# A change to a kernel

A Trainium2 kernel in raw Bass. Each change is traced through the code before it is run; then its result is given, and at the end why.

## The inputs

From the reference program:

~~~python
D_MODEL = 1024
BATCH = 1
SEQ = 1024
DEPTH = 2
CHUNK = 64
EPS = 1e-6
NEG = -1e30
N_EVEN = (DEPTH + 1) // 2
N_ODD = DEPTH // 2
SSD_HEADS = 16
SSD_HEAD_DIM = 64
SSD_INNER = SSD_HEADS * SSD_HEAD_DIM
SSD_GROUPS = 2
SSD_HPG = SSD_HEADS // SSD_GROUPS
SSD_STATE = 128
SSD_GN = SSD_GROUPS * SSD_STATE
SSD_XBC = SSD_INNER + 2 * SSD_GN
SSD_CONV = 4
ML_HEADS = 4
ML_QK_DIM = 128
ML_V_DIM = 256
ML_QK = ML_HEADS * ML_QK_DIM
ML_INNER = ML_HEADS * ML_V_DIM
ML_CONV = 4
DA_HEADS = 8
DA_QK_DIM = 64
DA_V_DIM = 2 * DA_QK_DIM
DA_QK = DA_HEADS * 2 * DA_QK_DIM
DA_INNER = DA_HEADS * DA_V_DIM
Q_BLOCK = 128
ALIBI_SLOPES = tuple(2.0 ** (-8.0 * (h + 1) / DA_HEADS) for h in range(DA_HEADS))
AB_SIZES = (SSD_INNER, SSD_XBC, SSD_HEADS, ML_INNER, ML_QK, ML_QK, ML_INNER, ML_HEADS, ML_HEADS, ML_INNER)
AB_SPLITS = tuple(int(s) for s in np.cumsum(AB_SIZES)[:-1])
AB_COLS = int(sum(AB_SIZES))
AB_OUT = SSD_INNER + ML_INNER
C_COLS = int(sum(C_SIZES))
~~~

The reference program's inputs, by name, type and shape:

~~~text
x: float32 [1, 1024, 1024]
ab_norm_g: float32 [1, 1024]
ab_w_in: float32 [1, 1024, 6680]
ab_ssd_conv_w: float32 [1, 4, 1536]
ab_ssd_conv_b: float32 [1, 1536]
ab_dt_bias: float32 [1, 16]
ab_a_log: float32 [1, 16]
ab_d_skip: float32 [1, 16]
ab_ssd_norm_g: float32 [1, 1024]
ab_ml_conv_w: float32 [1, 4, 1024]
ab_ml_conv_b: float32 [1, 1024]
ab_i_bias: float32 [1, 4]
ab_f_bias: float32 [1, 4]
ab_ml_norm_g: float32 [1, 1024]
ab_w_out: float32 [1, 2048, 1024]
c_norm_g: float32 [1, 1024]
c_w_in: float32 [1, 1024, 4096]
c_lam_q1: float32 [1, 64]
c_lam_k1: float32 [1, 64]
c_lam_q2: float32 [1, 64]
c_lam_k2: float32 [1, 64]
c_subln_g: float32 [1, 128]
c_w_out: float32 [1, 1024, 1024]
final_norm_g: float32 [1024]
~~~

## The kernel

This version passes the check below. Parts that the changes do not touch are left out, as marked.

~~~python
from contextlib import ExitStack
import numpy as np
import concourse.bass as bass
from concourse import mybir
F32 = mybir.dt.float32
F32R = mybir.dt.float32r
BF16 = mybir.dt.bfloat16
ALU = mybir.AluOpType
ACT = mybir.ActivationFunctionType
AX = mybir.AxisListType
P = 128
SEQ = 1024
D = 1024
TILES = SEQ // P
KT = D // P
BLK = 512
EPS = 1e-6
MASKED = -1e30
SSD_HEADS, SSD_DIM, SSD_STATE, SSD_GROUPS = 16, 64, 128, 2
SSD_INNER = SSD_HEADS * SSD_DIM
SSD_XBC = SSD_INNER + 2 * SSD_GROUPS * SSD_STATE
ML_HEADS, ML_QK, ML_V = 4, 128, 256
ML_INNER = ML_HEADS * ML_V
CONV = 4
GATES = SSD_HEADS + 2 * ML_HEADS
DECAYS = SSD_HEADS + ML_HEADS
# ... lines 27 to 55 left out
    def sb(self, name, shape, dt=F32):
        return self.ctx.enter_context(self.nc.sbuf_tensor(f"{self.tag}_{name}", shape, dt))
    def ps(self, name, shape, dt=F32):
# ... lines 59 to 71 left out
                     pattern=[[-1, P]], channel_multiplier=1).then_inc(sem, 1)
PRODUCTS = {"1": ("B11", "11"), "2": ("B21", "12"), "3": ("B22", "s4"), "4": ("T4", "22"), "5": ("T1", "s1"),
            "6": ("T2", "s2"), "7": ("T3", "s3")}
ORDER = "1267543"
FIRST = (("B11", "11"), ("B21", "12"), ("B12", "11"), ("B22", "12"), ("B11", "s1"), ("D21", "22"), ("B12", "s1"), ("T3", "22"))
SLOTS = 3
T_DT, T_DA, T_EACS, T_NACS, T_U, T_EMT = 0, 16, 32, 48, 64, 68
T_SEL, T_ALL = 72, 76
def projection_ab(nc, keep, x, w_in, rows, feat_cols, feat_out, tok_blocks, tok_out, vectors):
    nrows = sum(r.shape[0] for r in rows)
    nf, nt = len(feat_cols), len(tok_blocks)
    nb = nf + nt
    HB, HK = BLK // 2, KT // 2
    kinds = "".join("f" * (n < nf) + "t" * (n < nt) for n in range(max(nf, nt)))
    number = [kinds[:n].count(kinds[n]) for n in range(nb)]
    tokens_upto = [kinds[:n].count("t") for n in range(nb)]
    after = lambda n, kind: n > 0 and kinds[n - 1] == kind
# ... lines 89 to 94 left out
    with ExitStack() as ctx:
# ... lines 96 to 101 left out
        b11, b12, b21, t2 = (m.sb(n, [P, HK, HB]) for n in ("b11", "b12", "b21", "t2"))
        b22 = [m.sb(f"b22{i}", [P, HK, HB]) for i in (0, 1)]
        out_raw = m.sb("out_raw", [P, 4, GAPS + SEQ])
        c_acc = [m.sb(f"c_acc{i}", [P, SEQ]) for i in (0, 1)]
        p1 = m.sb("p1", [P, 2, BLK])
        h_f = [m.sb(f"h_f{i}", [P, KT, P]) for i in (0, 1)]
        s1_f = [m.sb(f"s1_f{i}", [P, HK, P]) for i in (0, 1)]
# ... lines 109 to 115 stand in the diff
        x_in = [p1[:, :, :].rearrange("p a n -> p (a n)"), c_acc[0][:, :], c_acc[1][:, :],
                b22[1][:, :, :].rearrange("p a n -> p (a n)")]
        row_in = s1_f[0][:, 0, :]
# ... lines 119 to 124 stand in the diff
        g_st = [h_f[0][0:GATES, 4 * i:4 * i + 4, :].rearrange("p a b -> p (a b)") for i in (0, 1)]
        flat = lambda t: t[:, :, :].rearrange("p a b -> p (a b)")
        area_a, area_b, area_c, area_d = flat(h_f[1]), flat(s1_f[0]), flat(s1_f[1]), flat(h_f[0])
        per_gate = lambda a, o, w: a[:, o:o + TILES * w].rearrange("p (c g) -> p c g", g=w)
        raw = per_gate(area_a, 0, GATES)
        arg, narg, e, sg, s2 = (per_gate(area_a, 192 + 160 * i, DECAYS) for i in range(5))
        q, sp_, xg = (per_gate(area_b, 160 * i, DECAYS) for i in range(3))
# ... lines 132 to 137 stand in the diff
        table, g_rows = keep["table"], keep["rows"]
        pair = lambda s: [(bank[2 * j], bank[2 * j + 1]) for j in (s // 2 if s < F0 else (s - F0) % 4,)][0]
        t_bank = [[bank[4], bank[5]], [bank[6], bank[7]]]
        g_bank = [bank[6], bank[5]]
# ... lines 142 to 145 left out
        names = """rows_in x_landed0 x_landed1 x_landed2 x_landed3 b11_in b12_in b21_in b22_in0 b22_in1 g_landed ident_ok zeroed
                   rows_T cols_ok squared mean_ok rstd_ok diag_ok x_T d_h d_sum a_hi d_low
                   a_whi l_wlo d_sumw full a_p1 a_first d_out a_out a_tap tapped conv_ok silu_ok c_stored0 c_stored1
                   g_diff g_split g_split_lo g_full g_staged vec_in g_pe g_step g_exp
                   t_stored0 t_stored1 t_stored2 t_stored3 t_stored4 t_stored5 t_stored6 t_stored7""".split()
        S = {n: m.sem(n) for n in names}
        filled = lambda n, p, b: 2 * seq(n, p) + b + 1
        outs = lambda n, e, b: 14 * (n - 1) + 2 * e + b + 1
        C11, U2, U3, C22, U4, C21, C12 = range(7)
        LAST_READ = {"2": C11, "6": U2, "7": U3, "5": U4, "4": C21, "3": C12}
# ... lines 156 to 163 stand in the diff
        def _(sp):
            def load_x(t):
                if t >= XIN:
# ... lines 167 to 253 left out
        def _(gp):
            identity(gp, ident, S["ident_ok"], 2)
            gp.memset(keep["half"][:, :], -0.5).then_inc(S["zeroed"], 1)
            gp.memset(out_raw[:, :, 0:GAPS], 0.0).then_inc(S["zeroed"], 1)
            gp.memset(tri[:, :], 1.0).then_inc(S["zeroed"], 1)
# ... lines 259 to 261 left out
            def scale_of(t):
                r = rstd[:, t:t + 1]
                gp.wait_ge(S["squared"], t + 1)
                gp.tensor_scalar(r, sumsq[:, t:t + 1], 1.0 / D, EPS, ALU.mult, ALU.add).then_inc(S["mean_ok"], 1)
                gp.wait_ge(S["mean_ok"], t + 1)
                gp.tensor_tensor(r, r, half, ALU.pow).then_inc(S["rstd_ok"], 1)
# ... lines 268 to 273 left out
            def low_weights(s):
                n, p = step_at(s)
                gp.wait_ge(S["a_whi"], s + 1)
                gp.tensor_tensor(w_lo[s % SLOTS][:, :, :], operand(n, split_of(n, p))[:, :, :],
                                 w_hi[s % SLOTS][:, :, :].bitcast(F32), ALU.subtract).then_inc(S["l_wlo"], 1)
# ... lines 279 to 299 left out
        def _(act):
# ... lines 301 to 310 left out
            def high_late(t):
# ... lines 312 to 314 left out
                nc.scalar.copy(A["22"][0][:, :, ts], h_f[t % 2][:, HK:KT, :]).then_inc(S["a_hi"], 1)
# ... lines 316 to 347 left out
            def first_tap(n, f):
# ... lines 349 to 358 left out
                nc.scalar.activation(c_acc[f % 2][:, :], out_raw[:, f, 0:SEQ], ACT.Identity, scale=cols[:, i + KT:i + KT + 1],
                                     bias=cols[:, i + KT + CONV * FEAT_T:i + KT + CONV * FEAT_T + 1]).then_inc(S["a_tap"], 1)
# ... lines 361 to 369 left out
            def keep_gates(s):
                act.wait_ge(S["g_full"], s + 1)
                act.wait_ge(S["d_low"], 8 + 5 * 3)
                nc.scalar.copy(g_st[s], g_bank[s][0:GATES, :]).then_inc(S["g_staged"], 1)
# ... lines 374 to 407 left out
            def gate_exps(n):
                if n == 3:
                    act.wait_ge(S["g_step"], 5)
                    nc.scalar.activation(a_neg, vec_bc[:, GATES:], ACT.Exp).then_inc(S["g_exp"], 1)
                    nc.scalar.activation(e, narg, ACT.Exp).then_inc(S["g_exp"], 1)
                if n == 7:
                    act.wait_ge(S["g_step"], 23)
# ... lines 415 to 421 stand in the diff
                gate_exps(n)
                for k, p in enumerate(ORDER):
                    s = seq(n, p)
# ... lines 425 to 442 left out
        def _(dve):
# ... lines 444 to 463 left out
            def sums_of_tile(t):
# ... lines 465 to 470 left out
                dve.tensor_tensor(s1_f[t % 2][:, :, :], h21, h22, ALU.add).then_inc(S["d_sum"], 1)
                dve.wait_ge(S["d_sum"], 4 * u + 1)
                dve.tensor_tensor(h21, raw_11[:, :, ts], h21, ALU.subtract).then_inc(S["d_sum"], 1)
                dve.wait_ge(S["d_sum"], 4 * u + 2)
                dve.tensor_tensor(raw_11[:, :, ts], s1_f[t % 2][:, :, :], raw_11[:, :, ts], ALU.subtract).then_inc(S["d_sum"], 1)
                dve.wait_ge(S["d_sum"], 4 * u + 3)
                dve.tensor_tensor(raw_12[:, :, ts], raw_12[:, :, ts], raw_11[:, :, ts], ALU.subtract).then_inc(S["d_sum"], 1)
# ... lines 478 to 486 left out
            def sum_weights(n, o):
# ... lines 488 to 512 left out
                dve.tensor_tensor(into[:, :, :], x0[:, :, :], x1[:, :, :], ALU.subtract).then_inc(S["d_sumw"], 1)
            def quarters(n, e):
                p = "2675543"[e]
                for b in (0, 1):
# ... lines 517 to 536 left out
                    if e == C21:
                        dve.tensor_tensor(into, src, acc, ALU.subtract).then_inc(S["d_out"], 1)
                    else:
                        dve.tensor_tensor(into, acc, src, ALU.add).then_inc(S["d_out"], 1)
            def conv(n, f):
                i = 4 * number[n] + f
                acc = c_acc[f % 2][:, :]
                raw = lambda j: out_raw[:, f, j:j + SEQ]
# ... lines 545 to 551 left out
            steps = [0]
            def chain(ins):
                steps[0] += 1
                ins.then_inc(S["g_step"], 1)
                dve.wait_ge(S["g_step"], steps[0])
            fg = slice(SSD_HEADS, DECAYS)
            g_ps = {g: pair(st)[0] for st, g in borrowed.items()}
            arrived = lambda g: dve.wait_ge(S["g_pe"], 1 + list(G_FREE).index(g))
            def gate_inputs():
                arrived("raw")
                chain(dve.tensor_copy(vec_bc, g_ps["raw"][:, 256:256 + GATES + SSD_HEADS]))
                chain(dve.tensor_tensor(raw, g_ps["raw"][:, 0:TILES * GATES].rearrange("p (c g) -> p c g", g=GATES),
                                        mid(vec_bc[:, 0:GATES], TILES), ALU.add))
                chain(dve.tensor_copy(arg[:, :, 0:SSD_HEADS], raw[:, :, 0:SSD_HEADS]))
                chain(dve.tensor_scalar(arg[:, :, fg], raw[:, :, SSD_HEADS + ML_HEADS:GATES], -1.0, None, ALU.mult))
                chain(dve.scalar_tensor_tensor(out=narg, in0=arg, scalar=-1.0, in1=arg, op0=ALU.mult, op1=ALU.min))
                chain(dve.tensor_copy(table[:, :, T_SEL:T_SEL + ML_HEADS],
                                      ident[:, 0:CH].rearrange("p (c h) -> p c h", h=ML_HEADS)))
            def softplus():
                dve.wait_ge(S["g_exp"], 2)
                chain(dve.tensor_scalar(q, e, 2.0, None, ALU.add))
                chain(dve.reciprocal(sg, q))
                chain(dve.tensor_tensor(sg, sg, e, ALU.mult))
                chain(dve.tensor_tensor(s2, sg, sg, ALU.mult))
                chain(dve.tensor_scalar(q, s2, 1.0 / 15, None, ALU.mult))
                for k in (13, 11, 9, 7, 5, 3):
                    chain(dve.scalar_tensor_tensor(out=q, in0=q, scalar=1.0 / k, in1=s2, op0=ALU.add, op1=ALU.mult))
                chain(dve.scalar_tensor_tensor(out=q, in0=q, scalar=1.0, in1=sg, op0=ALU.add, op1=ALU.mult))
# ... lines 580 to 584 left out
                assert steps[0] == G_NEEDS["sums"]
            def gate_sums():
                arrived("sums")
                chain(dve.tensor_copy(sg, g_ps["sums"][:, 0:TILES * DECAYS].rearrange("p (c h) -> p c h", h=DECAYS)))
                chain(dve.tensor_scalar(table[:, :, T_NACS:T_NACS + SSD_HEADS], sg[:, :, 0:SSD_HEADS], -1.0, None, ALU.mult))
                per_head = lambda t: t.rearrange("p (c h) -> p c h", h=ML_HEADS)
                chain(dve.tensor_tensor(per_head(u_tok), raw[:, :, SSD_HEADS:SSD_HEADS + ML_HEADS], sg[:, :, fg], ALU.subtract))
# ... lines 592 to 602 stand in the diff
                chain(dve.memset(m_prev_row, 0.0))
                chain(dve.tensor_copy(last_row, g_ps["ends"][0:1, 0:2 * CH]))
                assert steps[0] == G_FREE["ends"]
                by_head = lambda t, h: t.rearrange("p (c h) -> p h c", h=ML_HEADS)[:, h, :]
                for h in range(ML_HEADS):
                    chain(dve.tensor_tensor_scan(by_head(m_prev_row[:, ML_HEADS:], h), by_head(last_row[:, 0:CH], h),
# ... lines 609 to 622 left out
            dve.tensor_copy(cols[:, :], bank[3][:, 0:nrows]).then_inc(S["cols_ok"], 1)
            dve.wait_ge(S["cols_ok"], 1)
# ... lines 625 to 637 left out
            dve.tensor_tensor(g_raw[:, KT:, :], g_raw[:, HK:KT, :], g_raw[:, 0:HK, :], ALU.subtract).then_inc(S["g_diff"], 1)
            dve.wait_ge(S["g_diff"], 1)
            dve.tensor_copy(g_hi[:, :, :], g_raw[:, :, :]).then_inc(S["g_split"], 1)
            dve.wait_ge(S["g_split"], 1)
            dve.tensor_tensor(g_lo[:, :, :], g_raw[:, :, :], g_hi[:, :, :].bitcast(F32), ALU.subtract).then_inc(S["g_split_lo"], 1)
# ... lines 643 to 675 left out
        def _(pe):
            def transpose_tile(t):
                pe.wait_ge(S["diag_ok"], t + 1)
                if t == 1:
                    pe.wait_ge(S["cols_ok"], 1)
# ... lines 681 to 688 left out
            def product(n, p):
# ... lines 690 to 702 left out
                for b in (0, 1):
                    if F0 <= s < F0 + 4:
                        pe.wait_ge(S["a_first"], 2 * (s - F0) + b + 1)
                    if s >= F0 + 4:
# ... lines 707 to 711 left out
                        if b == 0 and s in borrowed:
                            pe.wait_ge(S["g_step"], G_FREE[borrowed[s]])
# ... lines 714 to 743 left out
            def gate_products(s, g):
# ... lines 745 to 747 left out
                if G_NEEDS[g]:
                    pe.wait_ge(S["g_step"], G_NEEDS[g])
                if g == "raw":
# ... lines 751 to 753 left out
                    pe.matmul(out[:, 256:256 + GATES + SSD_HEADS], ones_row, vec, start=True, stop=True)
                    for c in range(TILES):
                        mm = pe.transpose(out[:, c * GATES:(c + 1) * GATES], g_st[c // 4][:, (c % 4) * P:(c % 4 + 1) * P],
                                          ident[0:GATES, 0:GATES])
                elif g == "sums":
# ... lines 759 to 765 stand in the diff
                elif g == "starts":
                    mm = pe.transpose(out[0:CH, 0:1], m_prev_row[:, 0:CH], ident[0:1, 0:1])
                else:
                    pe.wait_ge(S["g_exp"], 5)
                    mm = pe.transpose(out[:, 0:CH], e_r, ident[0:CH, 0:CH])
                mm.then_inc(S["g_pe"], 1)
            transpose_tile(0)
            pe.wait_ge(S["rows_in"], 16 * len(rows))
            pe.wait_ge(S["ident_ok"], 2)
            pe.transpose(bank[3][:, 0:nrows], row_in[0:nrows, :], ident[0:nrows, 0:nrows]).then_inc(S["rows_T"], 1)
# ... lines 776 to 787 left out
def load_chunk(sp, chunk, feat, tok, n, par):
    t = bass.ds(n * P, P)
    landed = chunk["landed"][par]
    sp.dma_start(chunk["fe"][par][:, :, :], feat[:, :, t].rearrange("f p t -> p f t")).then_inc(landed, 16)
    sp.dma_start(chunk["gz"][par][:, :, :], tok[t, 0:3 * D].rearrange("p (k n) -> p k n", k=3)).then_inc(landed, 16)
# ... lines 793 to 799 left out
def scan_chunks(nc, keep, yT, feat, tok, chunk, w_out, w_ahead, load_consts):
# ... lines 801 to 803 left out
    with ExitStack() as ctx:
# ... lines 805 to 808 left out
        CH = TILES * ML_HEADS
# ... lines 810 to 814 left out
        b_tok = m.sb("b_tok", [P, SSD_GROUPS, SSD_STATE])
# ... lines 816 to 831 left out
        ssq = m.sb("ssq", [P, 6])
        rms = m.sb("rms", [P, 6])
        d_bc = m.sb("d_bc", [P, SSD_HEADS])
# ... lines 835 to 842 stand in the diff
                   d_meanm d_meany
                   l_xdt l_xe l_xd l_yd l_yz l_sdec l_rstdm l_rstdy""".split()
        S = {n: m.sem(n) for n in names}
# ... lines 846 to 865 left out
        def _(pe):
            pe.wait_ge(S["masks_ok"], 4)
            pe.wait_ge(S["const_in"], 16 * 3)
            pe.transpose(ps[:, 7, 0:AB_OUT_T], row_in[:, :], ident[0:AB_OUT_T, 0:AB_OUT_T]).then_inc(S["cols_T"], 1)
# ... lines 870 to 890 stand in the diff
                for k in range(8):
                    mm = pe.transpose(ps[:, k // 4, (k % 4) * P:(k % 4 + 1) * P], f[:, XS + k, :], ident[:, :])
                mm.then_inc(S["p_xT"], 1)
                pe.wait_ge(S["d_state"], n * 2)
                for k in range(2):
                    pe.transpose(ps[:, 3, k * P:(k + 1) * P], f[:, BT + k, :], ident[:, :])
# ... lines 897 to 903 stand in the diff
                for k in range(4):
                    pe.matmul(ps[:, 6, k * P:(k + 1) * P], g[0:CH, T_SEL + k:T_SEL + k + 1].broadcast_to([CH, P]), g_rows[0:CH, 0, :],
# ... lines 906 to 912 stand in the diff
                pe.wait_ge(S["a_dec"], n * 4 + 3)
                for k in range(4):
                    mm = pe.matmul(ps[:, 4, k * P:(k + 1) * P], f[:, KTL + k, :], f[:, QT + k, :], start=True, stop=True)
# ... lines 916 to 925 left out
            def outputs(n, par, prior):
                f = fe[par]
                pe.wait_ge(S["d_st"], n + 1)
                pe.wait_ge(S["d_qs"], n + 1)
                pe.wait_ge(S["d_cdec"], n + 1)
                pe.wait_ge(S["a_wm"], n + 1)
                pe.wait_ge(S["d_cmem"], n * 4)
                pe.wait_ge(S["a_dec"], n * 4 + 4)
                for h in range(ML_HEADS):
                    pe.matmul(ps[:, 4 + h, 0:VW], st[:, h, :], va[par][:, h, :], start=True, stop=False)
                    mm = pe.matmul(ps[:, 4 + h, 0:VW], qs[:, h, :], cmem[:, h, :], start=False, stop=True)
                    mm.then_inc(S["p_num"], 1)
                if behind_first(n):
                    turn(n - 1, 1)
                pe.wait_ge(S["d_kg"], n + 1)
                pe.wait_ge(S["d_btok"], n + 1)
                pe.wait_ge(S["d_wt"], n * 2 + 2)
                pe.wait_ge(S["d_state"], n * 2)
                for k in range(2):
                    mm = pe.matmul(ps[:, 2 + k, :], f[:, CT + k, :], state[:, k * 512:(k + 1) * 512], start=True, stop=True)
                    mm.then_inc(S["p_yoff"], 1)
                pe.wait_ge(S["l_xdt"], n + 1)
                pe.wait_ge(S["d_xtok"], n * 2 + 2)
                pe.wait_ge(S["d_yT"], n * 4)
                for h in range(SSD_HEADS):
                    mm = pe.matmul(ps[:, h // HG, (h % HG) * SSD_DIM:(h % HG + 1) * SSD_DIM], wt[:, h, :],
                                   xdt[:, h * SSD_DIM:(h + 1) * SSD_DIM], start=True, stop=True)
                    if h % HG == HG - 1:
                        mm.then_inc(S["p_ydiag"], 1)
                for h in range(ML_HEADS):
                    pe.wait_ge(S["d_h"], n * 4 + (h + 1))
                    mm = pe.matmul(ps[:, 4 + h, 0:VW], kg[:, h, :], va[par][:, h, :], start=True, stop=True)
                mm.then_inc(S["p_cmem"], 1)
                pe.wait_ge(S["l_xe"], n + 1)
                pe.wait_ge(S["d_t1"], n * 2 + 2)
                for k in range(2):
                    mm = pe.matmul(ps[:, 2 + k, :], b_tok[:, k, :], xe[:, k * 512:(k + 1) * 512], start=True, stop=True)
                mm.then_inc(S["p_state"], 1)
            weights(0, 0, 0)
            pe.wait_ge(S["zero_ok"], 2)
            pe.wait_ge(S["v_ones"], 2)
# ... lines 967 to 977 left out
        def _(act):
            def decays(n, first):
                if first:
                    act.wait_ge(S["g_ok"], n + 1)
                    act.wait_ge(S["d_wt"], n * 2)
                    act.wait_ge(S["d_eend"], n + 0)
                    act.wait_ge(S["l_xe"], n + 0)
                for q in (0, 1) if first else (2, 3):
                    act.wait_ge(S["p_acs"], n * 4 + (q + 1))
                    for k in range(4):
                        h = 4 * q + k
                        a = nc.scalar.activation(dec[:, h, :], ps[:, 4 + q % 2, k * P:(k + 1) * P], ACT.Exp,
                                                 bias=g[:, T_NACS + h:T_NACS + h + 1])
                    a.then_inc(S["a_dec"], 1)
# ... lines 992 to 1035 left out
        def _(gp):
            gp.memset(ident_bf[:, :], 0.0).then_inc(S["masks_ok"], 1)
            gp.memset(later[:, :], 0.0).then_inc(S["masks_ok"], 1)
            gp.wait_ge(S["masks_ok"], 2)
            gp.affine_select(out=ident_bf[:, :], in_=ident_bf[:, :], compare_op=ALU.not_equal, fill=1.0, base=0,
                             pattern=[[-1, P]], channel_multiplier=1).then_inc(S["masks_ok"], 1)
            gp.affine_select(out=later[:, :], in_=later[:, :], compare_op=ALU.is_ge, fill=MASKED,
                             base=0, pattern=[[1, P]], channel_multiplier=-1).then_inc(S["masks_ok"], 1)
            for v in va:
                gp.memset(v[:, :, ML_V:VW], 1.0).then_inc(S["v_ones"], 1)
            gp.memset(state[:, :], 0.0).then_inc(S["zero_ok"], 1)
            gp.memset(cmem[:, :, :], 0.0).then_inc(S["zero_ok"], 1)
            gp.wait_ge(S["zero_ok"], 2)
            gp.wait_ge(S["drow_ok"], 1)
            def body(n, par, prior):
                gp.wait_ge(S["d_xtok"], n * 2 + 2)
                gp.wait_ge(S["g_ok"], n + 1)
# ... lines 1053 to 1057 left out
                gp.tensor_tensor(hd(xe[:, :]), hd(xdt[:, :]),
                                 dec[:, :, P - 1:P].broadcast_to([P, SSD_HEADS, SSD_DIM]), ALU.mult).then_inc(S["l_xe"], 1)
# ... lines 1060 to 1065 left out
                gp.tensor_tensor(y[:, 0:D], y[:, 0:D], x_tok[:, :], ALU.add).then_inc(S["l_yd"], 1)
                gp.wait_ge(S["d_meanm"], n + 1)
                gp.tensor_tensor(rms[:, 2:6], rms[:, 2:6], half[:, 0:4], ALU.pow).then_inc(S["l_rstdm"], 1)
                gp.wait_ge(S["l_yd"], n + 1)
                gp.wait_ge(in_landed[par], prior * 48 + 48)
                gp.tensor_tensor(y[:, 0:D], y[:, 0:D], gz[par][:, 0, :], ALU.mult).then_inc(S["l_yz"], 1)
                gp.wait_ge(S["d_meany"], n + 1)
                gp.tensor_tensor(rms[:, 0:2], rms[:, 0:2], half[:, 0:2], ALU.pow).then_inc(S["l_rstdy"], 1)
            over(gp, 0, TILES, body)
        @block.vector
        def _(dve):
            dve.wait_ge(S["cols_T"], 1)
# ... lines 1078 to 1090 stand in the diff
                dve.wait_ge(S["l_yd"], n + 0)
                dve.wait_ge(S["l_xdt"], n + 0)
                for k in (0, 1):
                    dve.tensor_copy(x_tok[:, k * 512:(k + 1) * 512], ps[:, k, :]).then_inc(S["d_xtok"], 1)
                dve.wait_ge(S["p_bc"], n + 1)
                dve.tensor_copy(b_tok[:, :, :], ps[:, 3, 0:2 * P].rearrange("p (a t) -> p a t", a=2)).then_inc(S["d_btok"], 1)
# ... lines 1097 to 1103 left out
                dve.wait_ge(in_landed[par], prior * 48 + 48)
                dve.tensor_tensor(qs[:, :, :], fe[par][:, QT:QT + 4, :], b4(7), ALU.mult).then_inc(S["d_qs"], 1)
# ... lines 1106 to 1113 left out
                dve.tensor_tensor(e_end[:, :], dec[:, :, P - 1:P].rearrange("p h a -> p (h a)"),
                                  g[:, T_EACS:T_EACS + SSD_HEADS], ALU.mult).then_inc(S["d_eend"], 1)
# ... lines 1116 to 1127 left out
            def outputs(n, par, prior, next_tables=lambda: None):
# ... lines 1129 to 1134 left out
                dve.tensor_tensor(den2[:, :], den2[:, :], g[:, T_EMT:T_EMT + ML_HEADS], ALU.max).then_inc(S["d_den"], 1)
# ... lines 1136 to 1145 left out
                for k in (0, 1):
                    c = slice(k * 512, (k + 1) * 512)
                    dve.wait_ge(S["p_yoff"], n * 2 + (k + 1))
                    dve.tensor_tensor(hd(t1[:, c]), hd(ps[:, 2 + k, :]),
                                      last(g[:, T_EACS + HG * k:T_EACS + HG * (k + 1)], SSD_DIM), ALU.mult).then_inc(S["d_t1"], 1)
                for k in (0, 1):
# ... lines 1152 to 1154 left out
                    dve.tensor_tensor(y[:, c], ps[:, k, :], t1[:, c], ALU.add).then_inc(S["d_y"], 1)
                dve.wait_ge(S["a_sqm"], n * 4 + 4)
                dve.tensor_scalar(rms[:, 2:6], ssq[:, 2:6], 1.0 / ML_V, EPS, ALU.mult, ALU.add).then_inc(S["d_meanm"], 1)
                dve.wait_ge(S["p_cmem"], n + 1)
                for h in range(ML_HEADS):
                    dve.scalar_tensor_tensor(out=cmem[:, h, :], in0=cmem[:, h, :], scalar=c_dec[:, h:h + 1],
                                             in1=ps[:, 4 + h, 0:VW], op0=ALU.mult, op1=ALU.add).then_inc(S["d_cmem"], 1)
# ... lines 1162 to 1164 left out
                for k in (0, 1):
                    c = slice(k * 512, (k + 1) * 512)
                    dve.tensor_tensor(state[:, c], state[:, c], ps[:, 2 + k, :], ALU.add).then_inc(S["d_state"], 1)
                dve.wait_ge(S["l_rstdm"], n + 1)
                for h in range(ML_HEADS):
                    v = slice(h * ML_V, (h + 1) * ML_V)
                    yb = y[:, D + h * ML_V:D + (h + 1) * ML_V]
                    a = dve.scalar_tensor_tensor(out=yb, in0=yb, scalar=rms[:, 2 + h:3 + h], in1=gz[par][:, 1, v],
                                                 op0=ALU.mult, op1=ALU.mult)
                a.then_inc(S["d_yb"], 1)
# ... lines 1175 to 1185 stand in the diff
            ssd_means(TILES - 1)
            turn(TILES - 1, 0)
            turn(TILES - 1, 1)
def out_projection(nc, tag, yT, x, w_out, w_ahead, x1):
# ... lines 1190 to 1192 left out
    with ExitStack() as ctx:
# ... lines 1194 to 1201 left out
        ps = m.ps("ps", [P, 8, 512])
        S = {n: m.sem(n) for n in "a_yhi a_whi d_ylo d_wlo p_part d_x1 x_landed x1_stored".split()}
# ... lines 1204 to 1226 left out
        half = lambda t, c: t[:, 4 * (c % 2):4 * (c % 2) + 4, :, :]
        whole = lambda c: yT[:, 4 * (c % 2):4 * (c % 2) + 4, QT * (c // 2 % Q):QT * (c // 2 % Q) + QT, :]
        @block.scalar
        def _(act):
            for i in range(PIECES):
                if i >= 2:
                    act.wait_ge(S["p_part"], TILES * (i - 1))
                for c in (2 * i, 2 * i + 1):
                    nc.scalar.copy(half(y_hi[i % 2], c), whole(c)).then_inc(S["a_yhi"], 1)
# ... lines 1236 to 1239 left out
        def _(dve):
            def residual(j):
                dve.wait_ge(S["x_landed"], 16 * (j + 1))
                for t in range(TILES):
                    dve.wait_ge(S["p_part"], TILES * (Q * (j + 1) - 1) + t + 1)
                    dve.tensor_tensor(xr[:, t, :], ps[:, t, :], xr[:, t, :], ALU.add).then_inc(S["d_x1"], 1)
            for i in range(PIECES):
                if i == Q + 1:
                    residual(0)
                for c in (2 * i, 2 * i + 1):
                    dve.wait_ge(S["a_yhi"], c + 1)
                    dve.tensor_tensor(half(y_lo[i % 2], c), whole(c), half(y_hi[i % 2], c).bitcast(F32),
                                      ALU.subtract).then_inc(S["d_ylo"], 1)
                    if c % 2 == 0:
                        dve.wait_ge(S["a_whi"], i + 1)
                        dve.tensor_tensor(w_lo[i % 2][:, :, :], w_raw[i % 2][:, :, :], w_hi[i % 2][:, :, :].bitcast(F32),
                                          ALU.subtract).then_inc(S["d_wlo"], 1)
# ... lines 1257 to 1276 left out
def layer2(nc, x1, norm_g, w_in, lams, subln_g, w_out, final_g, yt_dram, z_dram, out):
# ... lines 1278 to 1329 left out
    BATCH = 4
    OUT_ORDER = (0, 1, 2, 3, 6, 7, 5, 4)
    at_upto = [sum(n % TILES // 4 + 1 for n in range(m)) for m in range(N + 1)]
    with ExitStack() as ctx:
# ... lines 1334 to 1352 left out
        ident = m.sb("ident", [P, P])
# ... lines 1354 to 1357 left out
        half = m.sb("half", [P, BATCH])
# ... lines 1359 to 1368 left out
        ps = m.ps("ps", [P, 8, 512])
# ... lines 1370 to 1391 left out
        S = {n: m.sem(n) for n in names}
# ... lines 1393 to 1399 left out
        def _(sp):
# ... lines 1401 to 1429 left out
            with nc.allow_non_contiguous_dma(reason="a column of 128 gains"):
                sp.dma_start(row_in[0:KT, :], norm_g).then_inc(S["rows_in"], 16)
# ... lines 1432 to 1437 left out
            for i, r in enumerate(lams):
                sp.dma_start(lam_in[:, i, :], r.broadcast_to([P, F])).then_inc(S["const_in"], 16)
# ... lines 1440 to 1476 left out
            sp.dma_start(fin[:, :], final_g.broadcast_to([P, D])).then_inc(S["fin_in"], 16)
# ... lines 1478 to 1490 left out
        def _(gp):
            def low_unit(u):
                w = u % UNITS_RING
                gp.wait_ge(S["w_high"], u + 1)
                gp.tensor_tensor(w_lo[:, w, :], w_raw[u % W_RAW][:, :], w_hi[:, w, :].bitcast(F32),
                                 ALU.subtract).then_inc(S["l_wlo"], 1)
            gp.memset(ident[:, :], 0.0).then_inc(S["pool_ok"], 1)
            gp.memset(half[:, :], -0.5).then_inc(S["pool_ok"], 1)
# ... lines 1499 to 1502 left out
            for t in range(TILES):
# ... lines 1504 to 1507 left out
                gp.tensor_scalar(r, sumsq[t % 2][:, :], 1.0 / D, EPS, ALU.mult, ALU.add).then_inc(S["mean_ok"], 1)
                gp.wait_ge(S["mean_ok"], t + 1)
                gp.tensor_tensor(r, r, half[:, 0:1], ALU.pow).then_inc(S["rstd_ok"], 1)
                if t < EARLY:
# ... lines 1512 to 1514 left out
                    gp.tensor_tensor(diag[t % 2], ident[:, :], r.broadcast_to([P, P]), ALU.mult).then_inc(S["diag_ok"], 1)
# ... lines 1516 to 1530 left out
            def norm(b):
                gp.wait_ge(S["d_mean"], b + 1)
                gp.tensor_tensor(rs[b % 2][:, :], rs[b % 2][:, :], half[:, :], ALU.pow).then_inc(S["l_rstd"], 1)
# ... lines 1534 to 1544 left out
            for i in range(TILES):
                gp.wait_ge(S["d_fmean"], i + 1)
                gp.tensor_tensor(fs[:, i:i + 1], fs[:, i:i + 1], half[:, 0:1], ALU.pow).then_inc(S["l_frstd"], 1)
        @block.scalar
        def _(act):
# ... lines 1550 to 1572 left out
            def keep(g):
# ... lines 1574 to 1665 left out
        def _(dve):
# ... lines 1667 to 1673 left out
            def low(t):
                ts = slice(t * P, (t + 1) * P)
                for s in (0, 1):
                    dve.wait_ge(S["hhi_ok"], t * 2 + (s + 1))
                    dve.tensor_tensor(h_lo[:, 4 * s:4 * s + 4, ts], h_f[t % 2][s],
                                      h_hi[:, 4 * s:4 * s + 4, ts].bitcast(F32), ALU.subtract).then_inc(S["h_ok"], 1)
# ... lines 1680 to 1697 left out
            def maxima(n):
# ... lines 1699 to 1704 left out
                for j, s in ((0, s0[n % 2]), (1, s1[n % 2])):
                    dve.tensor_tensor_reduce(s[:, 0:W], score[j][:, 0:W], neg_dist[:, SEQ - W:SEQ], -SLOPES[h], 3e38,
                                             ALU.add, ALU.min, nm[n % 2][:, j:j + 1]).then_inc(S["d_t"], 1)
            def combine(n):
# ... lines 1709 to 1718 left out
                dve.scalar_tensor_tensor(out=s0[b][:, 0:W], in0=s1[b][:, 0:W], scalar=coef[b][:, 0:1],
                                         in1=s0[b][:, 0:W], op0=ALU.mult, op1=ALU.add).then_inc(S["d_a"], 1)
# ... lines 1721 to 1726 left out
            def head_means(b):
                dve.wait_ge(S["a_ss"], BATCH * (b + 1))
                dve.tensor_scalar(rs[b % 2][:, :], rs[b % 2][:, :], 1.0 / DA_V, EPS, ALU.mult, ALU.add).then_inc(S["d_mean"], 1)
# ... lines 1730 to 1739 left out
            def gate_low(h):
                dve.wait_ge(S["a_yghi"], h + 1)
                dve.tensor_tensor(h_lo[:, h, :], yg[h % 2], h_hi[:, h, :].bitcast(F32), ALU.subtract).then_inc(S["d_yglo"], 1)
            dve.wait_ge(S["rows_T"], 1)
            dve.tensor_copy(cols[:, :], ps[:, 5, 0:KT]).then_inc(S["cols_ok"], 1)
            dve.wait_ge(S["cols_ok"], 1)
# ... lines 1746 to 1757 left out
            for i in (0, 1):
                dve.tensor_tensor_reduce(lam_w[:, i, :], lam_in[:, 2 * i, :], lam_in[:, 2 * i + 1, :], 1.0, 0.0,
                                         ALU.mult, ALU.add, lam2[:, i:i + 1]).then_inc(S["lam_sum"], 1)
# ... lines 1761 to 1764 left out
            dve.tensor_tensor(neg_lam[:, :], lam2[:, 1:2], lam2[:, 0:1], ALU.subtract).then_inc(S["lam_ok"], 1)
            dve.wait_ge(S["lam_ok"], 1)
            dve.tensor_scalar(neg_lam[:, :], neg_lam[:, :], -LAMBDA_INIT, None, ALU.add).then_inc(S["lam_ok"], 1)
# ... lines 1768 to 1803 left out
            def out_half(j, i):
                t, c = OUT_ORDER[i], slice(j * BLK, (j + 1) * BLK)
                dve.wait_ge(S["p_c"], TILES * j + i + 1)
                dve.tensor_tensor(x2[t][:, c], ps[:, t, :], x2[t][:, c], ALU.add).then_inc(S["d_x2"], 1)
# ... lines 1808 to 1825 left out
        def _(pe):
# ... lines 1827 to 1839 left out
            def step(i):
                g, k = divmod(i, KT)
                kind, a, b = groups[g]
                bank = bank_of(g)
# ... lines 1844 to 1917 left out
            pe.transpose(ps[:, 5, 0:KT], row_in[0:KT, :], ident[0:KT, 0:KT]).then_inc(S["rows_T"], 1)
# ... lines 1919 to 1966 left out
            for t in OUT_ORDER:
                out_step(0, t, KT - 1).then_inc(S["p_c"], 1)
# ... lines 1969 to 1974 left out
def hybrid(nc, x, ab_norm_g, ab_w_in, ab_ssd_conv_w, ab_ssd_conv_b, ab_dt_bias, ab_a_log, ab_d_skip, ab_ssd_norm_g,
# ... lines 1976 to 1979 left out
    def rows(v):
# ... lines 1981 to 1985 left out
    taps = [r for j in range(CONV) for r in (rows(ab_ssd_conv_w[0, j:j + 1, :]), rows(ab_ml_conv_w[0, j:j + 1, :]))]
    with ExitStack() as outer:
        outer.enter_context(nc.cleanup_on_exit())
# ... lines 1989 to 1995 stand in the diff
                       (C_OG, ACT.Sigmoid), (C_OG + BLK, ACT.Sigmoid), (C_V, ACT.Copy), (C_V + BLK, ACT.Copy)],
                      tok0, (ab_dt_bias, ab_i_bias, ab_f_bias, ab_a_log))
        y = Part(nc, outer, "y")
        yT = y.sb("yT", [P, TILES, AB_OUT_T, P])
        w_ahead = dict(raw=[y.sb(f"w_raw{i}", [P, OUT_QT, D // 2]) for i in (0, 1)],
# ... lines 2001 to 2037 left out
~~~

## The check

Each version is built for the chip and then run in the instruction-level simulator with its race detector on. The run must end, and the outputs must be finite and agree with the reference within bounds. A version can fail by a data race, a semaphore race, a deadlock, NaN or inf, wrong values, a read of memory that it has not written, or a refusal by the build. The simulator fills memory that was never written with NaN and refuses most reads of bytes that still belong to an earlier tile.

## Change 1, to the kernel above

~~~diff
--- before.py
+++ after.py
@@ -109,7 +109,6 @@
         cols = m.sb("cols", [P, nrows])
         sumsq = m.sb("sumsq", [P, TILES])
         rstd = m.sb("rstd", [P, TILES])
-        g_hi = m.sb("g_hi", [P, KT + HK, GATES], F32R)
         g_lo = m.sb("g_lo", [P, KT + HK, GATES], F32R)
         bank = [m.ps(f"bank{i}", [P, 512]) for i in range(8)]
         XIN = 4
@@ -119,6 +118,7 @@
         ident, tri, half = keep["ident"], keep["tri"], keep["half"][:, 0:1]
         junk = keep["table"][:, :, :].rearrange("p c k -> p (c k)").bitcast(BF16)[:, 0:D]
         diag = [keep["rows"][:, i, :] for i in (0, 1)]
+        g_hi = keep["dec_rows"][:, :].rearrange("p (k g) -> p k g", g=GATES)
         g_raw = p1[:, :, :].rearrange("p a n -> p (a n)")[:, 0:(KT + HK) * GATES].rearrange("p (k g) -> p k g", g=GATES)
         raw_11 = out_raw[:, :, GAPS + BLK:GAPS + SEQ]
         raw_12 = out_raw[:, :, GAPS:GAPS + BLK]
@@ -132,6 +132,9 @@
         vec_bc, a_neg = area_c[:, 0:GATES + SSD_HEADS], area_c[:, 40:40 + SSD_HEADS]
         vec, ones_row = area_c[0:1, 64:64 + GATES + SSD_HEADS], area_c[0:1, 128:128 + P]
         u_tok, b_tok = area_c[:, 256:288], area_c[:, 288:320]
+        acs = area_a[:, 192:192 + 2 * P]
+        acs_part = lambda i: acs.rearrange("p (j r s h) -> p s j r h", j=2, s=2, h=SSD_HEADS)[:, i, :, :, :]
+        dec_rows = keep["dec_rows"][:, 0:2 * P].rearrange("p (j t) -> p j t", j=2)
         CH = TILES * ML_HEADS
         u_r, b_r, l_r, m_r, e_r = (area_d[0:CH, P * i:P * (i + 1)] for i in range(5))
         last_row, m_prev_row, m_prev = area_d[0:1, 640:640 + 2 * CH], area_d[0:1, 704:704 + CH + ML_HEADS], area_d[0:CH, 768:769]
@@ -156,8 +159,8 @@
         sum_at = lambda n, o: ("D21", "T3").index(o) + 1 if n == 0 else 2 + 4 * (n - 1) + ("T1", "T2", "T3", "T4").index(o) + 1
         area_id = lambda i, k, b: 4 * i + 2 * k + b
         G_AT = {(2, 1): "raw", (6, 1): "sums", (8, 1): "rows", (10, 1): "ends", (11, 1): "starts", (12, 4): "floors"}
-        G_FREE = {"raw": 2, "sums": 23, "rows": 31, "ends": 34, "starts": 39, "floors": 44}
-        G_NEEDS = {"raw": 0, "sums": 22, "rows": 27, "ends": 38 - 6, "starts": 38, "floors": 43}
+        G_FREE = {"raw": 2, "sums": 23, "rows": 35, "ends": 38, "starts": 43, "floors": 48}
+        G_NEEDS = {"raw": 0, "sums": 22, "rows": 32, "ends": 36, "starts": 42, "floors": 47}
         borrowed = {seq(n, ORDER[k]) + 1: g for (n, k), g in G_AT.items()}
         block = ctx.enter_context(nc.Block())
         @block.sync
@@ -415,7 +418,7 @@
                     nc.scalar.activation(table[:, :, T_EACS:T_EACS + SSD_HEADS], sg[:, :, 0:SSD_HEADS], ACT.Exp
                                          ).then_inc(S["g_exp"], 1)
                 if n == 12:
-                    act.wait_ge(S["g_step"], 43)
+                    act.wait_ge(S["g_step"], 47)
                     nc.scalar.activation(g_rows[0:CH, 1, :], g_rows[0:CH, 1, :], ACT.Exp).then_inc(S["g_exp"], 1)
                     nc.scalar.activation(e_r, e_r, ACT.Exp, scale=-1.0).then_inc(S["g_exp"], 1)
             for n in range(1, nb):
@@ -592,11 +595,17 @@
                 chain(dve.tensor_copy(table[:, :, T_U:T_U + ML_HEADS], per_head(u_tok)))
                 chain(dve.tensor_copy(per_head(b_tok), sg[:, :, fg]))
                 chain(dve.tensor_copy(table[:, :, T_DT:T_DT + SSD_HEADS], sp_[:, :, 0:SSD_HEADS]))
-                chain(dve.tensor_copy(table[:, :, T_DA:T_DA + SSD_HEADS], xg[:, :, 0:SSD_HEADS]))
+                by_parity = sg[:, :, 0:SSD_HEADS].rearrange("p (r j) h -> p j r h", j=2)
+                for j in (0, 1):
+                    chain(dve.tensor_copy(acs_part(0)[:, j, :, :].bitcast(F32R), by_parity[:, j, :, :]))
+                    chain(dve.tensor_tensor(acs_part(1)[:, j, :, :].bitcast(F32R), by_parity[:, j, :, :], acs_part(0)[:, j, :, :],
+                                            ALU.subtract))
+                assert steps[0] == 32
             def row_maxima():
                 arrived("rows")
                 chain(dve.tensor_copy(u_r, g_ps["rows"][0:CH, 0:P]))
                 chain(dve.tensor_copy(b_r, g_ps["rows"][0:CH, P:2 * P]))
+                chain(dve.tensor_copy(dec_rows, g_ps["rows"][:, 2 * P:4 * P].rearrange("p (j t) -> p j t", j=2)))
                 chain(dve.tensor_tensor_scan(l_r, u_r, u_r, u_r[:, 0:1], ALU.max, ALU.max))
             def chunk_starts():
                 arrived("ends")
@@ -759,7 +768,9 @@
                     mm = pe.matmul(out[:, 0:TILES * DECAYS], tri[:, :], xg.rearrange("p c h -> p (c h)"), start=True, stop=True)
                 elif g == "rows":
                     pe.transpose(out[0:CH, 0:P], u_tok, ident[:, :])
-                    mm = pe.transpose(out[0:CH, P:2 * P], b_tok, ident[:, :])
+                    pe.transpose(out[0:CH, P:2 * P], b_tok, ident[:, :])
+                    for j in (0, 1):
+                        mm = pe.transpose(out[:, (2 + j) * P:(3 + j) * P], acs[:, j * P:(j + 1) * P], ident[:, :])
                 elif g == "ends":
                     pe.transpose(out[0:1, 0:CH], l_r[:, P - 1:P], ident[0:CH, 0:CH])
                     mm = pe.transpose(out[0:1, CH:2 * CH], b_r[:, P - 1:P], ident[0:CH, 0:CH])
@@ -835,8 +846,11 @@
         gcols = m.sb("gcols", [P, AB_OUT_T])
         ident, tri, half, table = keep["ident"], keep["tri"], keep["half"], keep["table"]
         g_rows = keep["rows"]
+        dec_rows = keep["dec_rows"][:, 0:2 * P].rearrange("p (j t) -> p j t", j=2)
+        heads_of = m.sb("heads_of", [P, TILES // 2, SSD_HEADS], F32R)
+        head_sel = m.sb("head_sel", [P, SSD_HEADS], F32R)
         ps = m.ps("ps", [P, 8, 512])
-        names = """drow_T cols_T cols_ok drow_ok v_ones zero_ok masks_ok g_ok
+        names = """drow_T cols_T cols_ok drow_ok v_ones zero_ok masks_ok heads_ok g_ok sel_ok
                    p_xT p_bc p_kT p_acs p_negm p_wint p_qk p_num p_yoff p_ydiag p_state p_cmem p_yT
                    d_xtok d_btok a_dec a_wm a_sqm a_sqy a_ynorm
                    d_wt d_eend d_st d_qs d_cdec d_gk d_kg d_den d_h d_cmem d_t1 d_y d_state d_yb d_yT
@@ -870,21 +884,21 @@
             pe.matmul(ps[:, 6, 0:SSD_HEADS], tri[0:1, :], drow[:, :], start=True, stop=True).then_inc(S["drow_T"], 1)
             pe.wait_ge(S["cols_ok"], 1)
             pe.wait_ge(S["drow_ok"], 1)
-            def decays(n, q):
+            def decays(n, par, q):
                 bank = 4 + q % 2
                 if q >= 2:
                     pe.wait_ge(S["a_dec"], n * 4 + (q - 1))
                 for k in range(4):
-                    h = T_DA + 4 * q + k
-                    pe.matmul(ps[:, bank, k * P:(k + 1) * P], g[:, h:h + 1].broadcast_to([P, P]), tri[:, :],
+                    h = 4 * q + k
+                    pe.matmul(ps[:, bank, k * P:(k + 1) * P], head_sel[:, h:h + 1].broadcast_to([P, P]), dec_rows[:, par, :],
                               start=(k == 0), stop=False, skip_group_check=True)
                 pe.matmul(ps[:, bank, :], ident_bf[:, :], mid(later[:, :], 4), start=False, stop=True,
                           skip_group_check=True).then_inc(S["p_acs"], 1)
             def weights(n, par, prior):
-                pe.wait_ge(S["g_ok"], n + 1)
+                pe.wait_ge(S["sel_ok"], n + 1)
                 pe.wait_ge(S["d_cmem"], n * 4)
-                decays(n, 0)
-                decays(n, 1)
+                decays(n, par, 0)
+                decays(n, par, 1)
                 pe.wait_ge(in_landed[par], prior * 48 + 48)
                 f = fe[par]
                 pe.wait_ge(S["d_y"], n * 2)
@@ -897,7 +911,7 @@
                 for k in range(2):
                     mm = pe.matmul(ps[:, 3, (2 + k) * P:(3 + k) * P], f[:, BT + k, :], f[:, CT + k, :], start=True, stop=True)
                 mm.then_inc(S["p_bc"], 1)
-                decays(n, 2)
+                decays(n, par, 2)
                 for k in range(4):
                     mm = pe.matmul(ps[:, 7, k * P:(k + 1) * P], g[0:CH, T_SEL + k:T_SEL + k + 1].broadcast_to([CH, P]), g_rows[0:CH, 1, :], start=True, stop=True)
                 mm.then_inc(S["p_wint"], 1)
@@ -906,7 +920,7 @@
                               start=(k == 0), stop=False, skip_group_check=True)
                 pe.matmul(ps[:, 6, :], ident_bf[:, :], mid(later[:, :], 4), start=False, stop=True,
                           skip_group_check=True).then_inc(S["p_negm"], 1)
-                decays(n, 3)
+                decays(n, par, 3)
                 for k in range(4):
                     mm = pe.transpose(ps[:, 2, k * P:(k + 1) * P], f[:, KTL + k, :], ident[:, :])
                 mm.then_inc(S["p_kT"], 1)
@@ -1078,13 +1092,18 @@
             dve.tensor_copy(gcols[:, :], ps[:, 7, 0:AB_OUT_T]).then_inc(S["cols_ok"], 1)
             dve.wait_ge(S["drow_T"], 1)
             dve.tensor_copy(d_bc[:, :], ps[:, 6, 0:SSD_HEADS]).then_inc(S["drow_ok"], 1)
-            def tables(n):
+            by_part = ident[:, :].rearrange("p (r s h) -> p s r h", s=2, h=SSD_HEADS)
+            dve.tensor_tensor(heads_of[:, :, :], by_part[:, 0, :, :], by_part[:, 1, :, :], ALU.add).then_inc(S["heads_ok"], 1)
+            dve.wait_ge(S["heads_ok"], 1)
+            def tables(n, prior):
                 dve.wait_ge(S["a_dec"], n * 4)
                 dve.wait_ge(S["a_wm"], n + 0)
                 dve.wait_ge(S["p_wint"], n + 0)
                 dve.wait_ge(S["l_xdt"], n + 0)
                 dve.tensor_scalar(g[:, :], table[:, bass.ds(n, 1), :].rearrange("p a k -> p (a k)"), 1.0, None,
                                   ALU.mult).then_inc(S["g_ok"], 1)
+                dve.tensor_scalar(head_sel[:, :], heads_of[:, bass.ds(prior, 1), :].rearrange("p a h -> p (a h)"), 1.0, None,
+                                  ALU.mult).then_inc(S["sel_ok"], 1)
                 dve.wait_ge(S["g_ok"], n + 1)
             def weights(n, par, prior, means=lambda: None, turned=lambda: None):
                 dve.wait_ge(S["p_xT"], n + 1)
@@ -1175,11 +1194,11 @@
             def ssd_means(n):
                 dve.wait_ge(S["a_sqy"], n * 2 + 2)
                 dve.tensor_scalar(rms[:, 0:2], ssq[:, 0:2], 1.0 / 512, EPS, ALU.mult, ALU.add).then_inc(S["d_meany"], 1)
-            tables(0)
+            tables(0, 0)
             weights(0, 0, 0)
             dve.wait_ge(S["zero_ok"], 2)
             def body(n, par, prior):
-                outputs(n, par, prior, lambda: tables(n + 1))
+                outputs(n, par, prior, lambda: tables(n + 1, prior + par))
                 weights(n + 1, 1 - par, prior + par, lambda: ssd_means(n), lambda: turn(n, 0))
             over(dve, 0, TILES - 1, body)
             outputs(TILES - 1, 1, (TILES - 1) // 2)
@@ -1989,7 +2008,7 @@
         o = Part(nc, outer, "k")
         keep = dict(table=o.sb("table", [P, TILES, T_ALL]), rows=o.sb("rows", [P, 2, P]), ident=o.sb("ident", [P, P]),
                     tri=o.sb("tri", [P, P]),
-                    half=o.sb("half", [P, ML_HEADS]))
+                    half=o.sb("half", [P, ML_HEADS]), dec_rows=o.sb("dec_rows", [P, (KT + KT // 2) * GATES], F32R))
         projection_ab(nc, keep, x_in, ab_w_in[0], [rows(ab_norm_g)] + taps + [rows(ab_ssd_conv_b), rows(ab_ml_conv_b)],
                       [C_XBC, C_XBC + BLK, C_XBC + 2 * BLK, C_Q, C_K], feat0,
                       [(C_ZA, ACT.Silu), (C_ZA + BLK, ACT.Silu), (C_ZB, ACT.Silu), (C_ZB + BLK, ACT.Silu),
~~~

### Trace

1. Hunks in order.
- `g_hi` loses its own SBUF tensor and becomes a view of `keep["dec_rows"]` (12 x 24 = 288 F32R columns).
- New views `acs` (area_a columns 192:448), `acs_part` and `dec_rows` (256 columns as [P, 2, 128]).
- `G_FREE`/`G_NEEDS` are renumbered. The ACT wait at n == 12 goes from 43 to 47.
- `gate_sums` drops the copy into `table[..., T_DA:...]` and adds four writes into `acs`. `row_maxima` adds the copy into `dec_rows`.
- PE "rows" adds two transposes into columns 256:512 of the borrowed bank.
- Scan: new `heads_of`, `head_sel`, semaphores `heads_ok` and `sel_ok`. `decays` takes `par` and multiplies `head_sel` by `dec_rows`. `weights` waits on `sel_ok` instead of `g_ok`.
- `tables(n, prior)` also writes `head_sel`. The callers pass `prior`.
- `hybrid`: `dec_rows` joins `keep`.

2. Step counts. `gate_inputs` has 6 chained instructions. The printed part of `softplus` has 5 + 6 + 1 = 12, giving 18; the omitted part must bring it to 22, as the assert against `G_NEEDS["sums"]` says. `gate_sums`: sg 23, NACS 24, u_tok 25, T_U 26, b_tok 27, T_DT 28, four acs writes 29 to 32. `assert steps[0] == 32` holds, and "rows" needs 32. `row_maxima`: u_r 33, b_r 34, dec_rows 35, scan 36. "rows" frees at 35 and "ends" needs 36. memset 37 and last_row 38 match the assert on `G_FREE["ends"]`. Four head scans reach 42, what "starts" needs. The remaining constants 43, 47 and 48 are the old 39, 43 and 44 plus 4, the net growth (-1 +4 +1). No deadlock shows in the printed counts.

3. Does `acs` overwrite live data? Area_a holds raw 0:192, arg 192:352, narg 352:512, e 512:672, sg 672:832, s2 832:992. `acs` at 192:448 covers arg and part of narg. The ACT reads of narg finish before `dve.wait_ge(S["g_exp"], 2)`. The printed arg reads are DVE's own, each chained. Omitted lines 580 to 584 come before "sums", so they precede the write. raw and sg stay outside the range.

4. Layout of the new table. `acs` column = j*128 + r*32 + s*16 + h, with r = 0..3. `by_parity` takes tile c = 2r + j. Part 0 is the F32R rounding of the cumulative sum, part 1 the remainder. All 256 columns are written by the four instructions (j, s). After the transpose, row r*32 + s*16 + h of block j holds one head over the 128 tokens.
`heads_of[p, r, h]` is ident at r*32+h plus ident at r*32+16+h, so it is 1 on exactly the two rows of that head. For chunk 5 (par 1, prior 2), rows 64+h and 80+h of block 1 give high + low of tile 5. The former product `g[DA]` against `tri` was the same cumulative sum that "sums" computes with `tri`. Values agree.

5. Does the copy into `dec_rows` race with reads of `g_hi`? DVE reads g_hi itself for `g_lo`. PE reads it for the gate product, whose bank is staged by `keep_gates` behind `g_full`. The DVE write comes after `arrived("rows")`, the third `g_pe` increment, on a later PE instruction. The Trainium skill's TensorE page says matmuls complete in program order, so that wait covers the earlier gate products.

6. The borrowed bank: "rows" now writes columns 0:512 of a [P, 512] F32 bank, 2048 bytes, exactly one bank. PE reuse waits for `G_FREE["rows"]` = 35, which is the copy out of columns 256:512. Closed.

7. `head_sel` reuse. For n = 0 there is no earlier reader. For n = 1, `dve.wait_ge(S["a_dec"], 4)` means ACT has finished all four groups of chunk 0, each behind a `p_acs` increment placed after the `head_sel` matmuls of that group. For n = 7 the value is 28. PE waits `sel_ok` >= n + 1. Is g still ordered for PE, which reads `g[0:CH, T_SEL + k:...]`? The g write precedes the `head_sel` write on the DVE queue, and the DVE page has the next op start only after the pipe empties, so an increment on the later op covers the earlier write. `heads_of` is closed by `dve.wait_ge(S["heads_ok"], 1)`.

8. Index of the call: the body passes `prior + par` with n + 1. n = 0: 0. n = 1: prior 0, par 1 gives 1, chunk 2. n = 6: prior 3, par 0 gives 3, chunk 7. Right, and inside `heads_of`'s 4 rows.

9. Operands: `head_sel` and `dec_rows` are both F32R, each written by DVE through an F32R view. The group ends with a bf16 matmul into the same F32 bank, as an accumulate. DVE's `dec_rows` copy takes one PSUM input and `acs` writes go to SBUF. Scan grows by 1152 + 256 + 64 = 1472 bytes per partition; the total cannot be formed from the printed lines.

10. The removed copy. The table row still has `T_DT, T_DA, ... = 0, 16, ...` with T_ALL = 76. Who now writes columns 16:32 of each tile? Printed writers: NACS, T_U, T_DT, T_SEL and EACS; `T_EMT` must be filled in omitted lines. None covers T_DA. Does anything still read them? Yes: `dve.tensor_scalar(g[:, :], table[:, bass.ds(n, 1), :]...)` takes all 76 columns, T_DA included, even though no matmul uses `g[T_DA]` any longer.

11. Could an earlier alias have written them? `junk` is the table as BF16, columns 0:D, that is 1024 x 2 = 2048 bytes = 512 F32 columns. Table columns of T_DA for tile n are 76n+16 to 76n+31. n = 0: 16 to 31, inside. n = 3: 244 to 259, inside. n = 6: 472 to 487, inside. n = 7: 548 to 563, outside 0:512. Tiles 0 to 6 hold stale but written bytes, harmless because nothing uses them. Tile 7's sixteen columns have no printed writer.

12. When is it met? In the body trip n = 6, `tables(7, 3)` copies `table[:, 7, :]`. It reads 64 bytes per partition that are NaN fill. No printed reader takes `g[:, 16:32]` further, so outputs would stay finite. The read itself is the fault, on every schedule. Omitted lines could hold another writer, but the only printed one was the removed line.

13. Weighing. Counts, layout, aliasing and the `sel_ok` hand-over all close. What stands is the unwritten T_DA slice of tile 7, certain on any order. The forecast is a refusal for a read of never-written memory, with NaN in an intermediate as the nearest alternative name for the same event.

Verdict before the run: it reads memory that it has not written, or goes out of bounds (chance of passing: 20 in 100).

### Result

The version read memory that it had not written, or went out of bounds.

~~~text
RuntimeError: Attempt to read data for sbuf tensor k_table (id: 6) accessed memory that's partially uninitialized
~~~

## Trying a fix

Steps 10 to 12 found it. `k_table` is `keep["table"]`; "partially uninitialized" fits tile 7's columns 16:32, flat 548 to 563, past `junk`'s 512. `g` needs every other column but not these, so copying around them repairs the read and keeps all step counts.

~~~diff
--- before.py
+++ after.py
@@ -1101,6 +1101,8 @@
                 dve.wait_ge(S["p_wint"], n + 0)
                 dve.wait_ge(S["l_xdt"], n + 0)
-                dve.tensor_scalar(g[:, :], table[:, bass.ds(n, 1), :].rearrange("p a k -> p (a k)"), 1.0, None,
-                                  ALU.mult).then_inc(S["g_ok"], 1)
+                for lo, hi in ((T_DT, T_DA), (T_EACS, T_ALL)):
+                    copied = dve.tensor_scalar(g[:, lo:hi].rearrange("p (a k) -> p a k", a=1),
+                                               table[:, bass.ds(n, 1), lo:hi], 1.0, None, ALU.mult)
+                copied.then_inc(S["g_ok"], 1)
                 dve.tensor_scalar(head_sel[:, :], heads_of[:, bass.ds(prior, 1), :].rearrange("p a h -> p (a h)"), 1.0, None,
                                   ALU.mult).then_inc(S["sel_ok"], 1)
~~~

The copies read columns 0:16 and 32:76, which have writers, `T_EMT` likely in left-out lines. Both follow the same waits, and only the second increments `g_ok`, so its count stays n + 1, as `d_yb` already does after four instructions. No space is added. The risks are a left-out reader of all of `g`, the build's view of the sliced dynamic access, and a second fault behind this one, such as PE's reliance on `sel_ok`. Chance of passing: 84 in 100.

The patched version passed the check.

The run confirms that the copy of columns 16:32 of `table` was the refused read, and that no other check failed behind it; the patched version was not run on a chip. It cures the fault and keeps the whole change. It costs one more copy per chunk: `tables` now copies the row of `table` in two parts, and `g_ok` sits on the second alone, so columns 0:16 rest on DVE queue order. That readers need none of `g[:, 16:32]` was partly a guess at left-out lines.

## Why change 1 failed

The deciding rule is in the check's text: a version can fail by a read of memory that it has not written, and a copy like the one in `tables` is refused whether or not anything uses the value. Before the change, the `T_DA` copy in `gate_sums` wrote that field in all eight tiles, which made the whole-row copy in `tables` legal.

On a chip the copy would put arbitrary bits into `g[:, 16:32]`, which no printed line uses once PE reads `head_sel`. By the code only the checker objects (not run).

The trace in hindsight. Steps 10 to 12 decided it, and their numbers recount correctly.

Step 7 is false in "the next op start only after the pipe empties". The Trainium skill's VectorE page calls this gap no data-visibility fence, and an op not held starts earlier. g is ordered for PE also by `decays(n, par, 2)`, waiting `a_dec` >= 4n + 1 before the `T_SEL` matmuls; ACT waits `g_ok` >= n + 1 before that increment. In the patched version that increment belongs to the copy of columns 32:76, which holds `T_SEL`, so the path still stands.

Steps 2, 10 and 11 rest on left-out lines: four softplus steps, the `T_EMT` writer, the `junk` writer. The pass of the patched version, which only stops reading the field, fits step 10's view that nothing else needed it; it does not show whether a left-out line writes part of it.

To carry over. When a change removes the write of one field of a table, check every read whose range still covers that field, whole-row copies included, and work out tile by tile which bytes an earlier alias had covered. Here the alias spans the first 512 of 608 columns.
